# A change to a kernel

A Trainium2 kernel in raw Bass. Each change is traced through the code before it is run; then its result is given, and at the end why.

## The inputs

From the reference program:

~~~python
D_MODEL = 1024
BATCH = 1
SEQ = 256
DEPTH = 2
CHUNK = 64
N_MIXERS = 2
N_CONV_LAYERS = (DEPTH + 1) // 2
N_MLA_LAYERS = DEPTH // 2
CONV_WIDTH = 31
MLA_HEADS = 8
MLA_NOPE = 128
MLA_ROPE = 64
MLA_V = 128
MLA_Q_RANK = 384
MLA_KV_RANK = 256
ROPE_THETA = 10000.0
Q_BLOCK = 128
PEER_HEADS = 8
PEER_N_KEYS = 128
PEER_N_EXPERTS = PEER_N_KEYS * PEER_N_KEYS
PEER_D_QUERY = 256
PEER_TOPK = 16
PEER_TOKEN_BLOCK = 128
LN_EPS = 1e-5
RMS_EPS = 1e-6
DEEPNORM_ALPHA = (2 * DEPTH) ** 0.25
DEEPNORM_BETA = (8 * DEPTH) ** -0.25
kernel_name = 'hybrid_conv_mla_peer_deepnorm'
_drawn_inputs = setup_inputs
def setup_inputs(seed: int = 0) -> dict:
    key = jax.random.key(seed)
    ks = jax.random.split(key, 32)
    f32 = jnp.float32
    D, L, Lc, Lm = D_MODEL, DEPTH, N_CONV_LAYERS, N_MLA_LAYERS
    nrm = lambda k, shape, s: jax.random.normal(k, shape, f32) * s
    gain = lambda k, shape: 1.0 + 0.02 * jax.random.normal(k, shape, f32)
    x = jax.random.normal(ks[0], (BATCH, SEQ, D), f32)
    offsets = jax.random.randint(ks[1], (BATCH, 1), 0, 4096, dtype=jnp.int32)
    positions = offsets + jnp.arange(SEQ, dtype=jnp.int32)[None, :]
    return {
        'x': x,
        'positions': positions,
        'conv_w_in': nrm(ks[2], (Lc, D, 2 * D), D ** -0.5),
        'conv_b_in': nrm(ks[3], (Lc, 2 * D), 0.02),
        'conv_w_dw': nrm(ks[4], (Lc, CONV_WIDTH, D), CONV_WIDTH ** -0.5),
        'conv_b_dw': nrm(ks[5], (Lc, D), 0.02),
        'conv_ln_g': gain(ks[6], (Lc, D)),
        'conv_ln_b': nrm(ks[7], (Lc, D), 0.02),
        'conv_w_out': nrm(ks[8], (Lc, D, D), D ** -0.5 * DEEPNORM_BETA),
        'conv_b_out': nrm(ks[9], (Lc, D), 0.02),
        'mla_w_in': nrm(ks[10], (Lm, D, MLA_Q_RANK + MLA_KV_RANK + MLA_ROPE), D ** -0.5),
        'mla_q_norm': gain(ks[11], (Lm, MLA_Q_RANK)),
        'mla_kv_norm': gain(ks[12], (Lm, MLA_KV_RANK)),
        'mla_w_uq': nrm(ks[13], (Lm, MLA_Q_RANK, MLA_HEADS * (MLA_NOPE + MLA_ROPE)), MLA_Q_RANK ** -0.5),
        'mla_w_uk': nrm(ks[14], (Lm, MLA_KV_RANK, MLA_HEADS * MLA_NOPE), MLA_KV_RANK ** -0.5),
        'mla_w_uv': nrm(ks[15], (Lm, MLA_KV_RANK, MLA_HEADS * MLA_V), MLA_KV_RANK ** -0.5 * DEEPNORM_BETA),
        'mla_w_out': nrm(ks[16], (Lm, MLA_HEADS * MLA_V, D), (MLA_HEADS * MLA_V) ** -0.5 * DEEPNORM_BETA),
        'peer_w_q': nrm(ks[17], (L, D, PEER_HEADS * PEER_D_QUERY), D ** -0.5),
        'peer_sub_keys': nrm(ks[18], (L, 2, PEER_N_KEYS, PEER_D_QUERY // 2), (PEER_D_QUERY // 2) ** -0.5),
        'peer_u': nrm(ks[19], (L, PEER_N_EXPERTS, D), D ** -0.5),
        'peer_v': nrm(ks[20], (L, PEER_N_EXPERTS, D), DEEPNORM_BETA),
        'ln1_g': gain(ks[21], (L, D)),
        'ln1_b': nrm(ks[22], (L, D), 0.02),
        'ln2_g': gain(ks[23], (L, D)),
        'ln2_b': nrm(ks[24], (L, D), 0.02),
    }
def setup_inputs(seed=0):
    import zlib
    import numpy as np
    out = dict(_drawn_inputs(seed))
    spreads = {}
    factors = {'mla_q_norm': 8.0, 'mla_kv_norm': 8.0}
    for name, (base, spread) in spreads.items():
        noise = np.random.default_rng([zlib.crc32(name.encode()), seed]).standard_normal(out[name].shape)
        drawn = base * np.exp(spread * noise) if base else spread * noise
        out[name] = __import__('jax').numpy.asarray(drawn.astype(out[name].dtype))
    for name, factor in factors.items():
        out[name] = (out[name] * factor).astype(out[name].dtype)
    return out
~~~

## The kernel

This version passes the check below. Parts that the changes do not touch are left out, as marked.

~~~python
from contextlib import ExitStack
import concourse.bass as bass
from concourse import mybir
F32 = mybir.dt.float32
F32R = mybir.dt.float32r
F16 = mybir.dt.float16
I32 = mybir.dt.int32
U32 = mybir.dt.uint32
ACT = mybir.ActivationFunctionType
ALU = mybir.AluOpType
AX = mybir.AxisListType
P = 128
D = 1024
T = 256
HALVES = T // P
KD = D // P
DEPTH = 2
# ... lines 18 to 20 left out
TAPS = 31
# ... lines 22 to 32 left out
PRODUCTS = 6
GROUPS = 4
WARM_START, WARM_X, WARM_NORM, WARM_SILU = 10, 4, 16, 7
PER_GROUP = KD // GROUPS
# ... lines 37 to 43 left out
PH = 8
NKEYS = 128
TOPK = 16
HP = 2 * PH
LOWEST = -3.0e38
RING = 3
RAW = 4
BANKS = 4
EARLY = 39
PAIRS = (NKEYS - 1 - EARLY) // 2
CHOSEN_AT = 37
EXP_AT = 28
PICK_LOWS = (31, 37)
TOP_LOWS = {3 * _i: 2 + 4 * _i for _i in range(1, 8)}
# ... lines 58 to 78 stand in the diff
ANGLES_AT = (16, 24, 32, 40)
TRIG_AT = 64
WEIGHTS_AT = (107, 111, 115)
STREAM = [("conv_in", 2 * KD), ("conv_out", KD), ("wq0", HP), ("u0", NKEYS), ("v0", NKEYS),
          ("mla_in", KQ + KKV + 1), ("mla_out", KD), ("wq1", HP), ("u1", NKEYS), ("v1", NKEYS)]
FIRST, BLOCKS = {}, {}
_g = 0
for _name, _n in STREAM:
    FIRST[_name], BLOCKS[_name] = _g, _n
    _g += _n
# ... lines 89 to 91 left out
PROJECTED["u0"] = PROJECTED["wq0"] + HP - LEAD["wq0"]
PROJECTED["wq1"] = PROJECTED["u0"] + NKEYS
PROJECTED["u1"] = PROJECTED["wq1"] + HP - LEAD["wq1"]
PARTS = 2
PART = KD // PARTS
X_PARTS = 4
X_PART = KD // X_PARTS
SPLITS_BEFORE = [X_PARTS + HALVES * GROUPS + HALVES * PARTS * _n for _n in range(2 * DEPTH - 1)]
C_BIN, C_BDW, C_LNG, C_LNB, C_TAPS = 0, 2 * KD, 3 * KD, 4 * KD, 5 * KD
# ... lines 101 to 106 left out
COLUMNS = NKEYS - TAIL
FIRST_COLUMNS, LAST_COLUMNS = 2, 3
Y_CHUNKS = 4
GROW_FROM, GROW_EVERY = 71, 8
FAR = {}
def far(name, n, slot):
    FAR[FIRST[name] + n] = slot
for _n, _room in enumerate((91, 99, 107, 44, 52)):
    far("conv_out", RING + _n, _room)
for _n, _room in enumerate((64, 75, 83, 0)):
    far("wq0", _n, _room)
U_FAR, U_FAR_FROM = (40, 48, 56), 9
for _layer in range(DEPTH):
    for _i in range(U_FAR_FROM, EARLY):
        _k = (_i - U_FAR_FROM) % (len(U_FAR) + RING)
        if _k < len(U_FAR):
            far(f"u{_layer}", _i, U_FAR[_k])
V_FAR = (0, 8, 16, 24, 32, 40, 48, 56)
V_FAR_LATE = 64
for _layer in range(DEPTH):
    for _i in range(GROW_FROM, NKEYS + (LEAD["mla_in"] if _layer == 0 else 0)):
        _k = (_i - GROW_FROM) % (len(V_FAR) + RING)
        if _k < len(V_FAR):
            far(f"v{_layer}", _i, V_FAR[_k])
far("v0", NKEYS + 3, V_FAR_LATE)
for _n, _room in enumerate((74, 82, 90, 12, 100)):
# ... lines 133 to 143 stand in the diff
def last_high(c):
    n = c - FIRST["v0"] if c < FIRST["mla_in"] else c - FIRST["v1"]
    return min(_g - 1, c + RING + max(0, n - GROW_FROM + 1) // GROW_EVERY)
def a_after(c):
    v0 = FIRST["v0"] if c < FIRST["mla_in"] else FIRST["v1"]
    n = c - v0
# ... lines 150 to 152 left out
    elif n == before_last:
        blocks = range(n + RING, n + KD)
    elif n == COLUMNS - 1:
        blocks = range(before_last + KD, NKEYS)
    else:
        blocks = range(0)
    return [v0 + m for m in blocks]
def last_high_u(n):
    if n < PICK_LOWS[0] - RING:
        return n + RING + min(n // 6, RING)
    return n + RING + (2 if n < 30 else 1 if n < 35 else 0)
def bank_of(n):
    return (n + RING) % BANKS
# ... lines 166 to 171 stand in the diff
            u_rows, blocks, out):
    with ExitStack() as ctx:
        def sb(name, shape, dtype=F32):
            return ctx.enter_context(nc.sbuf_tensor(name, shape, dtype))
        def sem(name):
            return ctx.enter_context(nc.semaphore(name))
        big_at = -(-nc.sbuf_base // 32) * 32
        big = sb("big", [P, NKEYS, T])
        far_homes = nc.alloc_sbuf_tensor_at("far_homes", [P, NKEYS, T], F32R, offset=big_at)
        raw = sb("raw", [P, RAW, D])
        high = sb("high", [P, RING, D], F32R)
        low = sb("low", [P, RING, D], F32R)
        xT = sb("xT", [P, KD, 2, T], F32R)
        xT_high, xT_low = xT[:, :, 0, :], xT[:, :, 1, :]
        cross = sb("cross", [P, 2, T])
        x = sb("x", [P, HALVES, D])
        aux = sb("aux", [P, 3 * D])
        ident = sb("ident", [P, P])
        ones = sb("ones", [P, P])
        index2 = sb("index2", [P, BATCHES, 2, BATCH, 2], F16)
        gate2 = sb("gate2", [P, BATCHES, 2, BATCH, 2], F16)
        iota16 = sb("iota16", [P, P], F16)
        warm = sb("warm", [P, 4])
        stats = sb("stats", [P, 64])
# ... lines 196 to 214 stand in the diff
        value_gate = room(52, KD * T).rearrange("p (k t) -> p k t", k=KD)
        padded = room(14, KD * ROW).rearrange("p (k t) -> p k t", k=KD)
        conv = room(24, KD * T).rearrange("p (k t) -> p k t", k=KD)
        rows_n = room(32, HALVES * D).rearrange("p (h n) -> p h n", h=HALVES)
        row_stats = room(10, 64)
# ... lines 220 to 222 left out
        keysT = room(73, 2 * NKEYS).rearrange("p (s n) -> p s n", s=2)
        queryT = room(112, HP * T).rearrange("p (j t) -> p j t", j=HP)
        scores = room(96, HALVES * HP * NKEYS).rearrange("p (j n) -> p j n", n=NKEYS)
        top_v = room(80, HALVES * HP * TOPK)
        cand_v = room(84, HALVES * PH * TOPK)
        cand_i = room(85, HALVES * PH * TOPK, U32)
        in_wide, shift, keep = room(86, T, U32), room(87, T, U32), room(88, T, U32)
        rank1_u, rank2_u = room(89, T, U32), room(93, T, U32)
        top_u = room(90, HALVES * HP * TOPK, U32)
        rest = [room(92, NKEYS), room(95, NKEYS)]
        gate_sum = room(94, HALVES * PH)
        gate_inv = room(94, T)[:, P:P + HALVES * PH]
        gate_scaled = room(90, T)
        cands = room(112, HALVES * PH * CANDS).rearrange("p (j c) -> p j c", c=CANDS)
# ... lines 237 to 285 left out
        ln_in = [sem(f"ln_rows_in_{n}") for n in range(2 * DEPTH)]
# ... lines 287 to 326 left out
        hots_ok = sem("onehots_made")
# ... lines 328 to 360 left out
        picks_in = sem("side_choice_in")
        side_x_in = sem("side_tokens_in")
        side_in = [sem(f"side_rows_in_{n}") for n in range(SIDE_BUFS)]
        side_used = sem("side_rows_used")
# ... lines 365 to 368 left out
        columns_sum = sem("columns_summed")
        side_zero = sem("side_columns_cleared")
        out_ok = sem("output_stored")
        def batches_before(layer):
            return layer * BATCHES
# ... lines 374 to 384 stand in the diff
            return bank[:, 0:PER_GROUP * P].rearrange("p (k t) -> p k t", t=P)
        def row_bank(h, k):
            at = k % PART * P
            if k // PER_GROUP == GROUPS - 1:
                return y[:, 0, (PER_GROUP * h + k % PER_GROUP) * P:][:, 0:P]
            return work[:, 2 * h + k // PART, at:at + P]
        def row_group(h, g):
            if g == GROUPS - 1:
                return y[:, 0, PER_GROUP * h * P:PER_GROUP * (h + 1) * P]
            at = PER_GROUP * g % PART * P
            return work[:, 2 * h + PER_GROUP * g // PART, at:at + PER_GROUP * P]
        def tap(k, w):
            at = C_TAPS + k * TAPS + w
            return conv_p[:, at:at + 1]
        def spread_gates(b):
            q = b % 2
            return y[:, 2 * q:2 * q + 2, :].rearrange("p u n -> p (u n)").rearrange(
                "p (t e) -> p e t", e=NKEYS)
        def columns_bank(k):
            bank = y[:, k, :] if k < Y_CHUNKS else work[:, k - Y_CHUNKS, :]
            return bank[:, 0:2 * DT].rearrange("p (s t) -> p s t", s=2)
# ... lines 406 to 409 left out
        def _(sp):
            def load(name, c):
                slot = c % RAW
# ... lines 413 to 415 left out
                sp.dma_start(raw[:, slot, :], src[c - FIRST[name]]).then_inc(landed[slot], 16)
# ... lines 417 to 438 left out
            sp.wait_ge(x_ready[0], 2 * DEPTH)
            sp.dma_start(out[0], x[:, 0, :]).then_inc(out_ok, 16)
            for part in range(PARTS):
                cols = slice(part * D // PARTS, (part + 1) * D // PARTS)
                sp.wait_ge(x_ready[1], PARTS * (2 * DEPTH - 1) + part + 1)
                sp.dma_start(out[1][:, cols], x[:, 1, cols]).then_inc(out_ok, 16)
            sp.wait_ge(out_ok, 16 * (1 + PARTS))
        def make_low(eng, ops, c):
            slot = c % RAW
            eng.wait_ge(high_made, c + 1)
            ops.tensor_tensor(low_at(c), raw[:, slot, :], high_at(c).bitcast(F32),
                              ALU.subtract).then_inc(low_made[slot], 1)
        @block.gpsimd
        def _(pool):
# ... lines 453 to 457 left out
            nc.gpsimd.memset(ident[:], 0.0).then_inc(pool_fill, 1)
# ... lines 459 to 464 left out
            right = slice(D // 2, D)
            pool.wait_ge(high_made, 1)
            nc.gpsimd.tensor_tensor(low[:, 0, right], raw[:, 0, right], high[:, 0, right].bitcast(F32),
                                    ALU.subtract).then_inc(low_made[0], 1)
            low_stage(3, FIRST["conv_out"] + 1)
            for w in range(2, TAPS):
                pool.wait_ge(product_ok, w + 1)
                total, product = pool_sums[:, w % 2, :], products[:, w % PRODUCTS, :]
                if w >= 4:
                    pool.wait_ge(pool_step, w - 3)
                nc.gpsimd.tensor_tensor(total, products[:, w - 2, :] if w < 4 else total, product,
                                        ALU.add).then_inc(pool_step, 1)
            pool.wait_ge(pool_step, TAPS - 2)
            nc.gpsimd.tensor_tensor(conv[:, POOL_CHUNK, :], pool_sums[:, 0, :], pool_sums[:, 1, :],
                                    ALU.add).then_inc(pool_conv, 1)
            for c in OUT_LOWS_POOL:
                make_low(pool, nc.gpsimd, c)
            for layer in range(DEPTH):
                u0 = FIRST[f"u{layer}"]
                pool.wait_ge(block_used, end_of[f"wq{layer}"])
                nc.gpsimd.memset(xT[:, :, :, DT:T].bitcast(F32), 0.0).then_inc(side_zero, 1)
                for n in range(RING, PICK_LOWS[0]):
# ... lines 487 to 497 stand in the diff
                    if before >= SIDE_BUFS:
                        pool.wait_ge(side_used, before - SIDE_BUFS + 1)
                    rows, at = (u_rows, n) if n < SIDE_ROWS else (v_rows, n - SIDE_ROWS)
                    nc.gpsimd.indirect_dma_start(
                        out=side_rows[before % SIDE_BUFS], out_offset=None, in_=rows,
# ... lines 503 to 509 stand in the diff
                    nc.gpsimd.memset(mask, 0.0).then_inc(pool_fill, 1)
                    nc.gpsimd.memset(k_masked, 0.0).then_inc(consts, 1)
                    pool.wait_ge(pool_fill, 2)
                    nc.gpsimd.memset(mask[0:CHUNK, CHUNK:P], MASKED).then_inc(consts, 1)
                    nc.gpsimd.memset(mask[0:CHUNK, 3 * P - CHUNK:3 * P], MASKED).then_inc(consts, 1)
                    low_stage(FIRST["mla_out"] + RING, FIRST["wq1"] + LEAD["wq1"])
        @block.tensor
        def _(pe):
            def wait_low(c):
                pe.wait_ge(low_made[c % RAW], c // RAW + 1)
            def project_merged(layer, pair):
                first = FIRST[f"u{layer}"]
                c0 = first + EARLY + 2 * pair
                for c in (c0, c0 + 1):
# ... lines 524 to 527 left out
                    both = work[:, bank, 0:2 * DT].rearrange("p (s t) -> p s t", s=2)
                    w_high, w_low = high_at(c), low_at(c)
                    for k in range(KD):
                        cols = slice(k * P, (k + 1) * P)
# ... lines 532 to 595 left out
            def lead(name, norm, h, blocks, width, out_, turn=False):
                rows = slice(h * P, (h + 1) * P)
# ... lines 598 to 621 left out
            def combine_block(a_slot, c, start, stop, halves=range(HALVES), sides=range(2)):
                w_high, w_low = high_at(c), low_at(c)
                for h in halves:
                    rows = slice(h * P, (h + 1) * P)
                    for n, (a, v) in enumerate(((xT_high, w_high), (xT_high, w_low), (xT_low, w_high))):
                        for m in sides:
                            mm = nc.tensor.matmul(y[:, 2 * h + m, :], a[:, a_slot, rows],
# ... lines 629 to 633 left out
            def columns_wide(c, slot, k, start):
                nc.tensor.matmul(columns_bank(k), high_at(c)[:, k * P:(k + 1) * P], xT[:, slot, :, 0:DT],
                                 start=start, stop=False)
            def columns_narrow(c, slot, k, stop):
                return nc.tensor.matmul(columns_bank(k)[:, 0, :], low_at(c)[:, k * P:(k + 1) * P],
                                        xT_high[:, slot, 0:DT], start=False, stop=stop)
            def combine_columns(c, slot, chunks, start):
                for k in chunks:
                    columns_wide(c, slot, k, start)
                for k in chunks:
                    mm = columns_narrow(c, slot, k, False)
                return mm
            def add_columns(h, m):
                tokens = range(h * P, min(DT, (h + 1) * P))
                for k in range(Y_CHUNKS * m, Y_CHUNKS * (m + 1)):
                    at = k % Y_CHUNKS * P
# ... lines 650 to 657 stand in the diff
                        wait_block(n)
                    mm = part(n, (1,), (0,))
                    if norm % 2 == 1 and i == 0:
                        pe.wait_ge(selector_ok, norm // 2 + 1)
                        pe.wait_ge(side_used, 2 * SIDE_ROWS * (norm // 2 + 1))
                        add_sides(0)
                        add_columns(1, 0)
                mm.then_inc(y_left, 1)
                for i, n in enumerate(blocks):
                    if i == turn_after and norm < 2 * DEPTH - 1:
# ... lines 668 to 719 left out
            for c, k in enumerate(PE_CHUNKS):
                pe.wait_ge(glu_ok, k + 1)
                pe.wait_ge(diag_in[c], 16 * DIAG_LOADS)
                for w in range(TAPS):
                    mm = nc.tensor.matmul(y[:, c, 0:T], diagonals[:, c, w * P:(w + 1) * P],
                                          padded[:, k, w:w + T], start=(w == 0), stop=(w == TAPS - 1))
                    if c == 1 and w == ROWS_AT:
# ... lines 727 to 729 left out
                        for n in range(SHARED):
                            rows = to_rows(n)
                        rows.then_inc(rows_mm, 1)
# ... lines 733 to 756 left out
            for layer in range(DEPTH):
                if layer == 1:
# ... lines 759 to 784 left out
                    def att_scores(h):
                        if h >= 2:
                            pe.wait_ge(att_m, h - 1)
                        for q in range(HALVES):
                            n = (q + 1) * P
                            cols = slice(q * P, q * P + n)
                            rows = slice(q * P, (q + 1) * P)
# ... lines 792 to 889 left out
                def spread(b):
                    before = batches_before(layer)
                    pe.wait_ge(hots_ok, before + b + 1)
                    if b >= 2:
                        pe.wait_ge(gated, before + b - 1)
                        pe.wait_ge(placed, before + b - 1)
# ... lines 896 to 910 left out
                pe.wait_ge(gated, batches_before(layer + 1))
                pe.wait_ge(placed, batches_before(layer + 1))
# ... lines 913 to 915 left out
                def wait_both(c):
                    wait_low(c)
                    pe.wait_ge(a_low, c + 1 - first + NKEYS * layer)
# ... lines 919 to 921 left out
                pe.wait_ge(emptied, PROJECTED[f"u{layer}"] + NKEYS)
                for c in range(first, first + FIRST_COLUMNS):
                    combine_columns(c, (c - first) % KD, range(Y_CHUNKS, KD), c == first).then_inc(block_used, 1)
                last = first + COLUMNS - LAST_COLUMNS
# ... lines 926 to 942 left out
        def _(act):
# ... lines 944 to 947 left out
            def make_high(c):
                assert c == rounded[0]
                rounded[0] += 1
                slot = c % RAW
                act.wait_ge(landed[slot], 16 * (c // RAW + 1))
                if c in USED_BEFORE:
                    act.wait_ge(block_used, USED_BEFORE[c])
                A(high_at(c), raw[:, slot, :], ACT.Copy).then_inc(high_made, 1)
            def highs_to(c):
                for n in range(rounded[0], c + 1):
                    make_high(n)
# ... lines 959 to 964 left out
            def ln_rows(n, rows=None):
                for r in rows or range(LN_ROWS[n]):
                    act.dma_start(aux[:, r * D:(r + 1) * D],
                                  ln_par[n, r:r + 1, :].to_broadcast([P, D])).then_inc(ln_in[n], 16)
# ... lines 969 to 999 left out
            A(high[:, 0, left], raw[:, 0, left], ACT.Copy).then_inc(first_high, 1)
            round_x(1)
            act.wait_ge(landed[0], 16)
            A(high[:, 0, right], raw[:, 0, right], ACT.Copy).then_inc(high_made, 1)
# ... lines 1004 to 1007 left out
            A(high[:, 1, left], raw[:, 1, left], ACT.Copy).then_inc(second_high, 1)
            act.wait_ge(landed[1], 16)
            A(high[:, 1, right], raw[:, 1, right], ACT.Copy).then_inc(high_made, 1)
# ... lines 1011 to 1073 left out
            for layer in range(DEPTH):
                if layer == 1:
                    g0 = FIRST["mla_in"]
                    def rms(part, h, rank):
                        n = HALVES * part + h
                        A(lat_sq[:, 0:rank], y[:, 2 * h + part, 0:rank], ACT.Square,
                          accum_out=rms_sum[:, n:n + 1]).then_inc(rms_sq, 1)
# ... lines 1081 to 1106 left out
                    def exps(h):
                        act.wait_ge(att_m, h + 1)
                        for q in range(HALVES):
                            cols = slice(q * P, q * P + (q + 1) * P)
                            n = 4 * (h % 2) + q
                            mm = A(probs[:, h % 2, cols], probs[:, h % 2, cols], ACT.Exp,
                                   bias=att_st[:, n:n + 1], scale=SCALE,
                                   accum_out=att_st[:, 8 + n:9 + n])
# ... lines 1115 to 1152 left out
                for c in range(full, end_of[wq]):
# ... lines 1154 to 1157 left out
                    A(cross[:, n % 2, :], work[:, c % RING, T:2 * T], ACT.Copy).then_inc(query_cross_ok, 1)
                    highs_to(c + RING)
                u0 = FIRST[f"u{layer}"]
                act.wait_ge(block_used, u0 + 1)
                make_high(u0 + RING)
# ... lines 1163 to 1166 left out
                def gelu(n):
                    A(hid[:, n, :], work[:, bank_of(n), 0:DT], ACT.Gelu).then_inc(emptied, 1)
                def gelu_pair(pair):
                    n, here = EARLY + 2 * pair, gated_tokens(pair)
                    banks = work[:, pair_banks(pair)]
                    act.wait_ge(sum_ok, PAIRS * layer + pair + 1)
                    if here < DT:
                        A(hid[:, n:n + 2, here:DT], banks[:, :, here:DT], ACT.Gelu)
                    A(banks[:, :, 0:here], banks[:, :, 0:here], ACT.Gelu).then_inc(late_ok, 1)
                def copy_cross(pair):
# ... lines 1177 to 1183 stand in the diff
                for n in range(EARLY):
                    if n == EXP_AT:
                        act.wait_ge(expo_in, layer + 1)
                        A(cand_v, cand_v, ACT.Exp).then_inc(expo_ok, 1)
                    gelu(n)
                    if n + 1 < EARLY:
                        act.wait_ge(block_used, u0 + n + 2)
# ... lines 1191 to 1196 stand in the diff
                    A(hid[:, done:, b * BATCH:(b + 1) * BATCH], spread_gates(b)[:, done:, :],
                      ACT.Copy, scale=1.0 / GATE_SCALE).then_inc(placed, 1)
                for pair in range(PAIRS):
                    n = u0 + EARLY + 2 * pair
                    act.wait_ge(block_used, n + 2)
                    copy_cross(pair)
                    if pair + 1 == PAIRS:
# ... lines 1204 to 1210 stand in the diff
                    if pair + 1 < PAIRS:
                        split_after(n + 2)
                def mla_weights(n):
                    js = slice(4 * n, 4 * n + 4)
                    act.wait_ge(a_low, 106)
# ... lines 1216 to 1220 left out
                for c in range(v0 + 1, v0 + RING):
                    a_hi(c)
                act.wait_ge(block_used, u0 + NKEYS)
                last = work[:, bank_of(NKEYS - 1), 0:DT]
                A(last, last, ACT.Gelu).then_inc(late_ok, 1)
                make_high(u0 + NKEYS - 1 + RING)
# ... lines 1227 to 1230 left out
                act.wait_ge(emptied, PROJECTED[f"u{layer}"] + NKEYS)
                end = end_of[f"v{layer}"]
                for c in range(v0, end - TAIL):
# ... lines 1234 to 1238 left out
                    if c == v0 + SIDE_GELU_AT:
                        act.wait_ge(side_used, SIDE_ROWS * (2 * layer + 1))
                        A(side_hid[:], side_hid[:], ACT.Gelu).then_inc(side_gelu, 1)
                    if layer == 0 and c - v0 in WEIGHTS_AT:
                        mla_weights(WEIGHTS_AT.index(c - v0))
                    if c == end - TAIL - LAST_COLUMNS:
                        for k in range(KD):
                            if k < KD - 1:
                                act.wait_ge(columns_done, (KD - 1) * layer + k + 1)
                            else:
                                act.wait_ge(block_used, end - TAIL)
                            A(yT[:, k, :], columns_bank(k)[:, 1, :], ACT.Copy).then_inc(columns_low, 1)
# ... lines 1251 to 1263 left out
        def _(dve):
            V = nc.vector
            count = [0]
            def step(ins):
                count[0] += 1
                ins.then_inc(v_step, 1)
                dve.wait_ge(v_step, count[0])
# ... lines 1271 to 1278 left out
            def layer_norm(n, h, end, bias_in=False, left=False):
                xs, ys = x[:, h, :], y[:, 2 * h:2 * h + 2, :].rearrange("p b n -> p (b n)")
                sides = [slice(m * D // 2, (m + 1) * D // 2) for m in range(2)]
                def add(cols):
# ... lines 1283 to 1291 left out
                def scale(cols):
                    V.scalar_tensor_tensor(xs[:, cols], xs[:, cols], stats[:, 32 + h:33 + h],
                                           aux[:, D:2 * D][:, cols], ALU.mult,
                                           ALU.add).then_inc(x_ready[h], 1)
# ... lines 1296 to 1306 left out
                else:
                    dve.wait_ge(block_used, end)
# ... lines 1309 to 1311 left out
                V.tensor_scalar(stats[:, 28 + h:29 + h], stats[:, 25 + 2 * h:26 + 2 * h], LN_EPS,
                                None, ALU.add).then_inc(var_ok, 1)
# ... lines 1314 to 1324 left out
            def split_xT(n, h):
                for part in range(PARTS):
                    dve.wait_ge(xT_hi_ok, SPLITS_BEFORE[n] + PARTS * h + part + 1)
                    at = (slice(None), slice(PART * part, PART * (part + 1)), slice(h * P, (h + 1) * P))
                    V.tensor_tensor(xT_low[at],
                                    work[:, 2 * h + part, :].rearrange("p (k t) -> p k t", t=P),
                                    xT_high[at].bitcast(F32), ALU.subtract).then_inc(xT_lo_ok, 1)
            def select(layer):
# ... lines 1333 to 1353 left out
                rows = HALVES * PH
# ... lines 1355 to 1412 left out
                V.tensor_tensor(chosen[:, 2, :].rearrange("p (j k) -> p j k", k=TOPK), cv,
                                gate_inv.unsqueeze(2).to_broadcast(shape),
                                ALU.mult).then_inc(chosen_ok, 1)
# ... lines 1416 to 1418 left out
            def make_onehots(layer, b):
                q, before = b % 2, batches_before(layer)
                if b >= 2:
                    dve.wait_ge(spread_ok, before + b - 1)
                each = iota16[:].unsqueeze(1).to_broadcast([P, 2 * BATCH, NKEYS])
                step(V.tensor_tensor(
                    in_pairs(onehots[:, q, 1:3].rearrange("p q n -> p (q n)")),
                    each.rearrange("p t (n d) -> p t n d", d=2),
                    index2[:, b].rearrange("p s t d -> p (s t) d").unsqueeze(2).to_broadcast(pairs),
                    ALU.is_equal))
            def scale_onehots(layer, b):
# ... lines 1430 to 1435 left out
                ins.then_inc(hots_ok, 1)
            def gate(layer, b):
                before = batches_before(layer)
                done = EARLY + 2 * PAIR_OF[b]
                dve.wait_ge(placed, before + b + 1)
                dve.wait_ge(emptied, PROJECTED[f"u{layer}"] + done)
                here = hid[:, 0:done, b * BATCH:(b + 1) * BATCH]
                V.scalar_tensor_tensor(here, spread_gates(b)[:, 0:done, :], 1.0 / GATE_SCALE, here,
                                       ALU.mult, ALU.mult).then_inc(gated, 1)
            def add_cross(layer, pair):
                dve.wait_ge(cross_ok, PAIRS * layer + pair + 1)
                sums = work[:, pair_banks(pair), 0:DT]
                V.tensor_tensor(sums, sums, cross[:, :, 0:DT], ALU.add).then_inc(sum_ok, 1)
            def late(layer, pair):
                n, here = EARLY + 2 * pair, gated_tokens(pair)
                dve.wait_ge(late_ok, (PAIRS + 1) * layer + pair + 1)
                dve.wait_ge(placed, batches_before(layer) + here // BATCH)
                V.tensor_tensor(hid[:, n:n + 2, 0:here], work[:, pair_banks(pair), 0:here],
                                hid[:, n:n + 2, 0:here], ALU.mult).then_inc(emptied, 2)
            def late_last(layer):
                n = NKEYS - 1
                dve.wait_ge(late_ok, (PAIRS + 1) * (layer + 1))
# ... lines 1458 to 1467 stand in the diff
                low_stage(u0 + PICK_LOWS[1], u0 + CHOSEN_AT + 3)
                dve.wait_ge(chosen_mm, layer + 1)
                twice = [P, BATCHES, BATCH, 2]
                def by_batch(ap):
                    return ap.rearrange("p (b t) -> p b t", t=BATCH).unsqueeze(3).to_broadcast(twice)
                step(V.tensor_scalar(gate_scaled[:, 0:DT], y[:, 1, 0:DT], GATE_SCALE, None, ALU.mult))
                V.tensor_copy(gate2[:, :, 1], by_batch(gate_scaled[:, 0:DT]))
                for s in range(2):
                    step(V.tensor_copy(index2[:, :, s], by_batch(y[:, 0, s * T:s * T + DT])))
                step(V.tensor_tensor(gate2[:, :, 0], by_batch(gate_scaled[:, 0:DT]), gate2[:, :, 1],
                                     ALU.subtract))
                low_stage(u0 + CHOSEN_AT + 3, u0 + EARLY + 1)
                for b in range(2):
                    make_onehots(layer, b)
                    scale_onehots(layer, b)
                    low_stage(u0 + EARLY + b + 1, u0 + EARLY + b + 2)
                low_stage(u0 + EARLY + 3, u0 + EARLY + 4)
                for pair in range(PAIRS):
                    n, b = EARLY + 2 * pair, BATCH_OF.get(pair)
                    more = b is not None and b + 2 < BATCHES
# ... lines 1488 to 1502 stand in the diff
                V.tensor_tensor(xT_low[:, n % KD, 0:DT], hid[:, n, :], xT_high[:, n % KD, 0:DT].bitcast(F32),
                                ALU.subtract).then_inc(a_low, 1)
            def combine(layer):
                v0, end = FIRST[f"v{layer}"], end_of[f"v{layer}"]
                for n in range(1, RING):
                    a_lo(layer, n)
                late_last(layer)
# ... lines 1510 to 1545 stand in the diff
                        angles(ANGLES_AT.index(c - v0 + RING))
                    if c == end - TAIL - LAST_COLUMNS:
                        for k in range(KD):
                            dve.wait_ge(columns_low, KD * layer + k + 1)
                            V.tensor_tensor(yT[:, k, :], columns_bank(k)[:, 0, :], yT[:, k, :],
                                            ALU.add).then_inc(columns_sum, 1)
                    for next_block in a_after(c):
                        a_lo(layer, next_block - v0)
                    low_stage(done, last_high(c) + 1)
                    done = last_high(c) + 1
                low_stage(done, end)
                done = max(done, end)
                if layer + 1 < DEPTH:
                    low_stage(done, FIRST["mla_in"] + 4)
            def angles(stage):
                big_half = 1.5 * 2.0 ** 23
                if stage == 0:
                    dve.wait_ge(mla_par_in, 16 * 2)
                    step(V.tensor_copy(angle, pos_i))
                    step(V.tensor_scalar(angle, angle, mla_p[:, M_FREQ:M_FREQ + 1], None, ALU.mult))
                    step(V.tensor_scalar(turns, angle, 0.15915494309189535, big_half, ALU.mult, ALU.add))
# ... lines 1567 to 1575 left out
                else:
                    spare = turns_hi
# ... lines 1578 to 1580 left out
                    V.tensor_scalar(turns, spare, -1.0, 1.5707963267948966, ALU.mult,
                                    ALU.add).then_inc(ang_ok, 1)
# ... lines 1583 to 1603 left out
            def glu(k):
                dve.wait_ge(emptied, k + 1)
                V.scalar_tensor_tensor(padded[:, k, PAD:PAD + T], work[:, 2 * k % BANKS, 0:T],
                                       conv_p[:, C_BIN + k:C_BIN + k + 1], value_gate[:, k, :],
                                       ALU.add, ALU.mult).then_inc(glu_ok, 1)
# ... lines 1609 to 1625 left out
            def next_tap(lane):
# ... lines 1627 to 1630 left out
                total = total_of(lane, n)
                done[lane] += 1
                if w == TAPS - 1 and k != SHARED:
                    dve.wait_ge(v_step, count[0])
                    tap_sum(k, w, total, start, conv[:, k, :]).then_inc(conv_done, 1)
# ... lines 1636 to 1649 left out
            V.tensor_tensor(conv[:, SHARED, :], conv[:, SHARED, :], total_of(0, 2),
                            ALU.add).then_inc(conv_done, 1)
# ... lines 1652 to 1654 left out
            for g in range(GROUPS):
                if g != 1:
                    dve.wait_ge(rows_mm, max(g, 1))
                for h in range(HALVES):
                    last = measure_rows(h, g)
            step(last)
            for h in range(HALVES):
                last = V.bn_aggr(row_stats[:, 48 + 2 * h:50 + 2 * h], row_stats[:, 24 * h:24 * h + 24])
            step(last)
            V.tensor_scalar(row_stats[:, 52:54], row_stats[:, 49:52:2], LN_EPS, None,
                            ALU.add).then_inc(cvar_ok, 1)
            dve.wait_ge(cstd_ok, 1)
            step(V.reciprocal(row_stats[:, 56:58], row_stats[:, 54:56]))
            for h in range(HALVES):
                for g in (0, 2, 3):
                    rows, n = (work[:, 2 * h, :], PART) if g == 0 else (row_group(h, g), PER_GROUP)
                    cols = slice(PER_GROUP * g * P, (PER_GROUP * g + n) * P)
                    last = V.tensor_scalar(rows_n[:, h, cols], rows,
                                           row_stats[:, 48 + 2 * h:49 + 2 * h], row_stats[:, 56 + h:57 + h],
                                           ALU.subtract, ALU.mult)
                    if g != 2:
                        last.then_inc(norm_ok, 1)
            def conv_low(h, g):
                dve.wait_ge(xT_hi_ok, X_PARTS + GROUPS * h + g + 1)
                at = (slice(None), slice(PER_GROUP * g, PER_GROUP * (g + 1)), slice(h * P, (h + 1) * P))
# ... lines 1680 to 1696 left out
            for layer in range(DEPTH):
                if layer == 1:
# ... lines 1699 to 1702 left out
                    def key_rows(h):
                        step(invert(1, h))
                        V.tensor_scalar(lat_rows[:, h, LEAD_COLS:], y[:, 2 * h + 1, 0:KV_RANK],
                                        rms_inv[:, 2 + h:3 + h], None, ALU.mult).then_inc(kv_rows_ok, 1)
# ... lines 1707 to 1739 left out
                    for q in range(4):
                        rows = slice(32 * q, 32 * (q + 1))
                        last = V.tensor_copy(k_masked[rows, q % 2, :], k_turned[rows, 0, :])
# ... lines 1743 to 1746 left out
                    def maxima(h):
# ... lines 1748 to 1754 left out
                        V.tensor_scalar(att_st[:, n:n + 2], att_st[:, 20:22], -SCALE, None,
                                        ALU.mult).then_inc(att_m, 1)
                    def normalise(h):
# ... lines 1758 to 1762 left out
                        V.tensor_scalar(probs[:, h % 2, P:3 * P], probs[:, h % 2, P:3 * P],
                                        att_st[:, 25:26], None, ALU.mult).then_inc(att_p, 1)
# ... lines 1765 to 1786 left out
                n, end = 2 * layer, end_of[("conv_out", "mla_out")[layer]]
# ... lines 1788 to 1801 left out
                for c in range(full, end_of[wq]):
                    dve.wait_ge(query_cross_ok, (HP - LEAD[wq]) * layer + c - full + 1)
                    V.tensor_tensor(queryT[:, c - FIRST[wq], :], work[:, c % RING, 0:T],
                                    cross[:, (c - full) % 2, :], ALU.add).then_inc(emptied, 1)
# ... lines 1806 to 1809 left out
                n, end = 2 * layer + 1, end_of[f"v{layer}"]
# ... lines 1811 to 1821 left out
    for _ in range(2):
# ... lines 1823 to 1827 left out
def kernel(x, positions, conv_w_in, conv_b_in, conv_w_dw, conv_b_dw, conv_ln_g, conv_ln_b,
# ... lines 1829 to 1844 left out
    def moving(w):
        n = w.shape[1]
        rows = w.reshape(KD, P, n).transpose(1, 0, 2).reshape(P, KD * n // D, D)
# ... lines 1848 to 1916 left out
~~~

## The check

Each version is built for the chip and then run in the instruction-level simulator with its race detector on. The run must end, and the outputs must be finite and agree with the reference within bounds. A version can fail by a data race, a semaphore race, a deadlock, NaN or inf, wrong values, a read of memory that it has not written, or a refusal by the build. The simulator fills memory that was never written with NaN and refuses most reads of bytes that still belong to an earlier tile. The race detector takes semaphore waits and drains, with what follows from them, as order. Queue order serves between TensorE's matmuls and transposes, except in the row-tile case below; on another engine it does not order a compute instruction's write after an earlier compute instruction's read, whatever the distance. It also counts as data races, when nothing orders them, two engines on one PSUM bank and 32-partition quadrant, reads included; two matmuls from different row tiles of one tiling mode into one bank and quadrant; and two Pool instructions in which different Q7 cores both read or both write the same 16 partitions, the cores being counted from each operand's start partition. A wait on an engine's compute instruction covers its earlier compute instructions. Most reads of SBUF or PSUM bytes last written under another tensor's name are refused, padding included.

## Change 1, to the kernel above

~~~diff
--- before.py
+++ after.py
@@ -58,21 +58,35 @@
 TALL, WIDE = 4, 4
 CANDS = TALL * TOPK + (TOPK - TALL) * WIDE
 BATCH = 8
-SIDE = 32
+SETS = ((32, 4),)
+SIDE = sum(_n for _n, _ in SETS)
 DT = T - SIDE
-SIDE_AT = P - SIDE
-SIDE_GROUPS = P // SIDE
-SIDE_ROWS = PH * TOPK // SIDE_GROUPS
-SIDE_BUFS = 3
-SIDE_DOTS_AT = {2 + _d * 7 // 4: _d for _d in range(SIDE_ROWS)}
-SIDE_GELU_AT = 58
-SIDE_SUMS_AT = {60 + _d * 7 // 4: _d for _d in range(SIDE_ROWS)}
+SIDE_ROOM = NKEYS * DT // T
+SET_ROWS = [PH * TOPK // _groups for _, _groups in SETS]
+SET_ENDS = [sum(SET_ROWS[:_i + 1]) for _i in range(len(SETS))]
+SET_AT = [P - sum(_n for _n, _ in SETS[:_i + 1]) for _i in range(len(SETS))]
+SIDE_GROUPS = sum(_groups for _, _groups in SETS)
+SIDE_ROWS = sum(SET_ROWS)
+SIDE_BUFS = (NKEYS - SIDE_ROOM) // 4 - len(SETS)
+MINE = 64 if SET_AT[-1] < 96 else 96
 BATCHES = DT // BATCH
-DENSE = 8
-PAIR_OF = [_b if _b < DENSE else DENSE + (_b - DENSE) * 7 // 4 for _b in range(BATCHES)]
+PAIR_OF = [_b * (PAIRS - 1) // (BATCHES - 1) for _b in range(BATCHES)]
 BATCH_OF = {_pair: _b for _b, _pair in enumerate(PAIR_OF)}
+POOL_LOWS_FROM = 6
+EARLY_DOTS = 30
+DOT_PAIRS = {}
+for _d in range(EARLY_DOTS):
+    DOT_PAIRS.setdefault(8 + _d * (PAIRS - 9) // (EARLY_DOTS - 1), []).append(_d)
+V_DOTS = SIDE_ROWS - EARLY_DOTS
+SIDE_DOTS_AT = {2 + _d * 7 // 4: EARLY_DOTS + _d for _d in range(V_DOTS)}
+SIDE_GELU_AT = max(SIDE_DOTS_AT) + 3
+SIDE_STEP = (114 - SIDE_GELU_AT - 2) / SIDE_ROWS
+SIDE_SUMS_AT = {SIDE_GELU_AT + 2 + int(_d * SIDE_STEP): _d for _d in range(SIDE_ROWS)}
 GATE_SCALE = 2.0 ** 15
 assert EARLY + 2 * PAIRS == NKEYS - 1 and PAIR_OF[-1] < PAIRS
+assert len(BATCH_OF) == BATCHES and len(SIDE_SUMS_AT) == SIDE_ROWS
+def set_of(d):
+    return next(i for i, end in enumerate(SET_ENDS) if d < end)
 OUT_EARLY = (12, 15, 19)
 OUT_HIGHS = (3, 4, 5, 6, 7, 8, 8, 8)
 OUT_LAG, OUT_WHOLE, OUT_TURN = 2, 2, 3
@@ -133,11 +147,18 @@
     far("mla_out", RING + _n, _room)
 for _n, _room in enumerate((112, 120, 0, 20)):
     far("wq1", _n, _room)
+SPARE = {FIRST[f"u{_layer}"] + _i for _layer in range(DEPTH) for _i in range(EARLY + RING, NKEYS, RING + 1)}
 OUT_LOWS_POOL = [FIRST["conv_out"] + _n for _n in (1, 2, 3, 4, 5, 7)]
-USED_BEFORE = {}
+USED_BEFORE, RING_SLOT = {}, {}
 _last = {}
 for _c in range(_g):
-    _home = ("far", FAR[_c]) if _c in FAR else _c % RING
+    if _c in FAR:
+        _home = ("far", FAR[_c])
+    elif _c in SPARE:
+        _home = "spare"
+    else:
+        _home = min(range(RING), key=lambda slot: _last.get(slot, slot - RING))
+        RING_SLOT[_c] = _home
     if _home in _last and (_c not in FAR or _last[_home] >= _c - 2 * (len(V_FAR) + RING)):
         USED_BEFORE[_c] = _last[_home] + 1
     _last[_home] = _c
@@ -166,6 +187,8 @@
 def pair_banks(pair):
     first = bank_of(EARLY + 2 * pair)
     return slice(first, first + 2)
+def hots_before(pair):
+    return min(BATCHES, 2 + sum(p < pair for p in PAIR_OF))
 def gated_tokens(pair):
     return BATCH * sum(p <= pair for p in PAIR_OF)
 def program(nc, x_rows, x_cols, positions, conv_par, diag, mla_par, ln_par, keys, w_uq, w_uk, w_uv,
@@ -196,19 +219,22 @@
         mla_p = sb("mla_p", [P, MLA_COLS])
         picks = sb("picks", [P, 2, SIDE_ROWS])
         side_hid = sb("side_hid", [P, SIDE_ROWS])
-        yT = sb("yT", [P, KD, DT])
+        spare_at = -(-nc.sbuf_base // 32) * 32
+        columns = sb("columns", [P, 2 * D])
+        spare = nc.alloc_sbuf_tensor_at("spare", [P, 2, D], F32R, offset=spare_at)
+        yT = columns[:, 0:KD * DT].rearrange("p (k t) -> p k t", t=DT)
         work = ctx.enter_context(nc.psum_tensor("work", [P, 4, 512], F32))
         y = ctx.enter_context(nc.psum_tensor("y", [P, 4, 512], F32))
         def room(slot, width, dtype=None):
             flat = big[:].rearrange("p b t -> p (b t)")[:, slot * T:slot * T + width]
             return flat if dtype is None else flat.bitcast(dtype)
         hid = room(0, NKEYS * DT).rearrange("p (b t) -> p b t", t=DT)
-        side_x = room(112, D)
+        side_x = [room(SIDE_ROOM + 4 * n, D) for n in range(len(SETS))]
         side_sum = side_x
-        side_rows = [room(116 + 4 * n, D) for n in range(SIDE_BUFS)]
+        side_rows = [room(SIDE_ROOM + 4 * (len(SETS) + n), D) for n in range(SIDE_BUFS)]
         own_picks = room(127, 2 * P).rearrange("p (s k) -> p s k", s=2)
         pick_ids = picks[:, 0, :].bitcast(I32)
-        selector = cross[:, 0, 0:P]
+        selector = [cross[:, 0, n * P:(n + 1) * P] for n in range(len(SETS))]
         iota = room(126, P)
         xT_in = room(0, KD * T).rearrange("p (k t) -> p k t", k=KD)
         conv_p = room(8, CONV_COLS)
@@ -374,11 +400,15 @@
         def high_at(c):
             if c in FAR:
                 return far_homes[:, FAR[c]:FAR[c] + 4, :].rearrange("p b t -> p (b t)")
-            return high[:, c % RING, :]
+            if c in SPARE:
+                return spare[:, 0, :]
+            return high[:, RING_SLOT[c], :]
         def low_at(c):
             if c in FAR:
                 return far_homes[:, FAR[c] + 4:FAR[c] + 8, :].rearrange("p b t -> p (b t)")
-            return low[:, c % RING, :]
+            if c in SPARE:
+                return spare[:, 1, :]
+            return low[:, RING_SLOT[c], :]
         def group_bank(h, g):
             bank = ((work[:, 0, :], y[:, 2, :], work[:, 1, :], y[:, 3, :]),
                     (work[:, 2, :], work[:, 0, :], work[:, 3, :], work[:, 1, :]))[h][g]
@@ -487,11 +517,16 @@
                     if n not in TOP_LOWS.values():
                         make_low(pool, nc.gpsimd, u0 + n)
                 pool.wait_ge(own_picked, layer + 1)
-                for g in range(SIDE_GROUPS):
-                    at = slice(SIDE * g, SIDE * (g + 1))
-                    nc.gpsimd.dma_start(picks[at], own_picks[SIDE_AT:P, :, SIDE_ROWS * g:SIDE_ROWS * (g + 1)]
-                                        ).then_inc(picks_in, 16)
-                    nc.gpsimd.dma_start(side_x[at], x[SIDE_AT:P, 1, :]).then_inc(side_x_in, 16)
+                for i, (n, groups) in enumerate(SETS):
+                    mine, rows, end_row = slice(SET_AT[i], SET_AT[i] + n), SET_ROWS[i], SET_ENDS[i]
+                    for g in range(groups):
+                        at = slice(n * g, n * (g + 1))
+                        nc.gpsimd.dma_start(picks[at, :, end_row - rows:end_row],
+                                            own_picks[mine, :, rows * g:rows * (g + 1)]).then_inc(picks_in, 16)
+                for i, (n, groups) in enumerate(SETS):
+                    for g in range(groups):
+                        at = slice(n * g, n * (g + 1))
+                        nc.gpsimd.dma_start(side_x[i][at], x[SET_AT[i]:SET_AT[i] + n, 1, :]).then_inc(side_x_in, 16)
                 pool.wait_ge(picks_in, 16 * SIDE_GROUPS * (layer + 1))
                 def gather(n):
                     before = 2 * SIDE_ROWS * layer + n
@@ -503,7 +538,14 @@
                         in_offset=bass.IndirectOffsetOnAxis(ap=pick_ids[:, at:at + 1], axis=0),
                         element_offset=layer * NKEYS * NKEYS * D
                     ).then_inc(side_in[before % SIDE_BUFS], 16)
-                for n in range(2 * SIDE_ROWS):
+                for n in range(SIDE_BUFS):
+                    gather(n)
+                for pair in range(POOL_LOWS_FROM, PAIRS):
+                    pool.wait_ge(hots_ok, batches_before(layer) + hots_before(pair))
+                    make_low(pool, nc.gpsimd, u0 + EARLY + 2 * pair + 4)
+                    for d in DOT_PAIRS.get(pair - 1, ()):
+                        gather(d + SIDE_BUFS)
+                for n in range(EARLY_DOTS + SIDE_BUFS - len(DOT_PAIRS.get(PAIRS - 1, ())), 2 * SIDE_ROWS):
                     gather(n)
                 if layer == 0:
                     pool.wait_ge(block_used, end_of["mla_in"])
@@ -650,8 +692,9 @@
                     nc.tensor.matmul(y[0:len(tokens), 2 * h + m, at:at + P],
                                      yT[:, k, tokens[0]:tokens[-1] + 1], ident[:], start=False, stop=False)
             def add_sides(m):
-                nc.tensor.matmul(y[:, 2 + m, :], selector, side_sum[:, m * 512:(m + 1) * 512],
-                                 start=False, stop=False)
+                for pick, total in zip(selector, side_sum):
+                    nc.tensor.matmul(y[:, 2 + m, :], pick, total[:, m * 512:(m + 1) * 512],
+                                     start=False, stop=False)
             def combine_second_half(part, norm, blocks, turn_after, wait_block=None):
                 for i, n in enumerate(blocks):
                     if wait_block is not None:
@@ -1177,7 +1220,7 @@
                     A(cross[:, :, 0:DT], work[:, pair_banks(pair), DT:2 * DT], ACT.Copy).then_inc(cross_ok, 1)
                 def split_after(c):
                     act.wait_ge(block_used, c + 1)
-                    make_high(c + RING)
+                    highs_to(min(c + RING + 1, u0 + NKEYS - 1 + RING - 1) if c > u0 + EARLY else c + RING)
                 v0 = FIRST[f"v{layer}"]
                 def a_hi(c):
                     A(xT_high[:, (c - v0) % KD, 0:DT], hid[:, c - v0, :], ACT.Copy).then_inc(a_high, 1)
@@ -1191,6 +1234,7 @@
                         highs_to(u0 + last_high_u(n + 1))
                 act.wait_ge(chosen_ok, layer + 1)
                 split_after(u0 + EARLY)
+                make_high(u0 + EARLY + RING + 1)
                 def place(b):
                     done = EARLY + 2 * PAIR_OF[b]
                     act.wait_ge(spread_ok, batches_before(layer) + b + 1)
@@ -1204,7 +1248,7 @@
                         act.wait_ge(gated, batches_before(layer + 1))
                         act.wait_ge(xT_free, layer + 1)
                         a_hi(v0)
-                    make_high(n + 1 + RING)
+                    highs_to(min(n + 2 + RING, u0 + NKEYS + RING - 2))
                     if pair in BATCH_OF:
                         place(BATCH_OF[pair])
                     gelu_pair(pair)
@@ -1458,10 +1502,19 @@
                 dve.wait_ge(placed, batches_before(layer + 1))
                 V.tensor_tensor(hid[:, n, :], work[:, bank_of(n), 0:DT], hid[:, n, :],
                                 ALU.mult).then_inc(emptied, 1)
+            def rows_of(n):
+                dve.wait_ge(side_in[n % SIDE_BUFS], 16 * (n // SIDE_BUFS + 1))
+                return side_rows[n % SIDE_BUFS]
+            def side_dot(layer, d):
+                rows = rows_of(2 * SIDE_ROWS * layer + d)
+                if d == 0:
+                    dve.wait_ge(side_x_in, 16 * SIDE_GROUPS * (layer + 1))
+                V.scalar_tensor_tensor(rows, rows, 1.0, side_x[set_of(d)], ALU.mult, ALU.mult,
+                                       accum_out=side_hid[:, d:d + 1]).then_inc(side_used, 1)
             def gate_blocks(layer):
                 u0 = FIRST[f"u{layer}"]
                 dve.wait_ge(chosen_ok, layer + 1)
-                mine = slice(SIDE_AT, P)
+                mine = slice(MINE, P)
                 V.scalar_tensor_tensor(own_picks[mine, 0, :].bitcast(I32), chosen[mine, 0, P:T], float(NKEYS),
                                        chosen[mine, 1, P:T], ALU.mult, ALU.add)
                 V.tensor_copy(own_picks[mine, 1, :], chosen[mine, 2, P:T]).then_inc(own_picked, 1)
@@ -1488,15 +1541,17 @@
                     add_cross(layer, pair)
                     if pair + 1 == PAIRS:
                         a_lo(layer, 0)
-                    make_low(dve, V, u0 + n + 4)
+                    if pair < POOL_LOWS_FROM:
+                        make_low(dve, V, u0 + n + 4)
                     if b is not None:
                         gate(layer, b)
+                    for d in DOT_PAIRS.get(pair, ()):
+                        side_dot(layer, d)
                     late(layer, pair)
-                    if more:
-                        make_onehots(layer, b + 2)
                     if pair + 1 < PAIRS:
                         make_low(dve, V, u0 + n + 5)
                     if more:
+                        make_onehots(layer, b + 2)
                         scale_onehots(layer, b + 2)
             def a_lo(layer, n):
                 dve.wait_ge(a_high, n + NKEYS * layer + 1)
@@ -1510,36 +1565,27 @@
                 make_low(dve, V, v0 + RING - 1)
                 done = v0 + RING
                 before = 2 * SIDE_ROWS * layer
-                step(V.memset(selector, 0.0))
-                for g in range(SIDE_GROUPS):
-                    at = slice(SIDE * g, SIDE * (g + 1))
-                    last = V.tensor_copy(selector[at, SIDE_AT:P], ident[at, at])
+                for i, (n, groups) in enumerate(SETS):
+                    step(V.memset(selector[i], 0.0))
+                    last = V.tensor_reduce(selector[i][:, SET_AT[i]:SET_AT[i] + n],
+                                           ident[:].rearrange("p (g t) -> p t g", t=n), AX.X, ALU.add)
                 last.then_inc(selector_ok, 1)
-                def rows_of(n):
-                    dve.wait_ge(side_in[n % SIDE_BUFS], 16 * (n // SIDE_BUFS + 1))
-                    return side_rows[n % SIDE_BUFS]
-                def side_dot(d):
-                    rows = rows_of(before + d)
-                    if d == 0:
-                        dve.wait_ge(side_x_in, 16 * SIDE_GROUPS * (layer + 1))
-                    V.scalar_tensor_tensor(rows, rows, 1.0, side_x, ALU.mult, ALU.mult,
-                                           accum_out=side_hid[:, d:d + 1]).then_inc(side_used, 1)
                 def side_weighted(d):
-                    n = before + SIDE_ROWS + d
+                    n, total = before + SIDE_ROWS + d, side_sum[set_of(d)]
                     weight = side_hid[:, d:d + 1]
                     if d == 0:
                         dve.wait_ge(side_gelu, layer + 1)
                         step(V.tensor_tensor(side_hid[:], side_hid[:], picks[:, 1, :], ALU.mult))
                     rows = rows_of(n)
                     dve.wait_ge(side_used, n)
-                    if d == 0:
-                        V.tensor_scalar(side_sum, rows, weight, None, ALU.mult).then_inc(side_used, 1)
+                    if d == 0 or d in SET_ENDS:
+                        V.tensor_scalar(total, rows, weight, None, ALU.mult).then_inc(side_used, 1)
                     else:
-                        V.scalar_tensor_tensor(side_sum, rows, weight, side_sum, ALU.mult,
+                        V.scalar_tensor_tensor(total, rows, weight, total, ALU.mult,
                                                ALU.add).then_inc(side_used, 1)
                 for c in range(v0, end - TAIL):
                     if c - v0 in SIDE_DOTS_AT:
-                        side_dot(SIDE_DOTS_AT[c - v0])
+                        side_dot(layer, SIDE_DOTS_AT[c - v0])
                     if c - v0 in SIDE_SUMS_AT:
                         side_weighted(SIDE_SUMS_AT[c - v0])
                     if layer == 0 and c - v0 + RING in ANGLES_AT:
~~~

### Trace

1. The hunks in order.
 - Constants: `SETS`, `SIDE_ROOM`, `SIDE_BUFS`, `MINE`, a new `PAIR_OF`, `DOT_PAIRS`, and new v-phase slots for dots and sums.
 - Block homes: `SPARE`, `RING_SLOT`, `USED_BEFORE`.
 - `hots_before` is a new helper.
 - SBUF: `yT` becomes a view of `columns`, with `spare` at the same bytes; `side_x`, `side_sum` and `selector` become lists.
 - `high_at`/`low_at` get a spare branch.
 - Pool: picks and side_x DMAs are regrouped; lows and gathers are interleaved over the pairs (`hots_ok`, `side_used`, `side_in`).
 - Tensor: `add_sides` loops over sets.
 - Scalar: highs run one block further ahead.
 - Vector: `side_dot` moves into the pair loop, `make_onehots` moves after the `make_low` of `u0 + n + 5`, and `selector` is built by a reduce.

2. Constants by hand. `PAIRS` = (127-39)//2 = 44. `SIDE` = 32, `DT` = 224, `SIDE_ROOM` = 128*224/256 = 112, `SET_ROWS` = [32], `SET_AT` = [96], `SIDE_GROUPS` = 4, `SIDE_BUFS` = 16//4-1 = 3, `MINE` = 96, `BATCHES` = 28. These equal the old values, so `side_x` stays at room 112 and the row buffers at 116, 120 and 124.
 `SIDE_SUMS_AT` runs from 8 to 8+int(31*3.3125) = 110, with distinct keys. The printed asserts hold.

3. `PAIR_OF` = `_b * 43 // 27`: b=0 gives 0, b=1 gives 1, b=2 gives 3, b=14 gives 22, b=26 gives 41, b=27 gives 43. All 28 are distinct. The old formula gave 8 + 19*7//4 = 41 for b=27. So the last batch now falls on pair 43, which is `PAIRS - 1`. What runs specially on that pair is taken in step 9.

4. Homes. With `_last.get(slot, slot - RING)`, the first blocks take slots 0, 1, 2, which matches the literal `high[:, 0, ...]` and `high[:, 1, ...]`. Spare blocks are u0+42, 46, ..., 126. Block 43 takes block 39's slot, 44 takes 40's, 45 takes 41's, and 46 reuses the spare of 42, so the distance is four. 127 takes 123's slot, v0 takes 124's, v0+1 takes 125's and v0+2 takes 127's. `USED_BEFORE` follows, and a low waits `high_made`, so low slots inherit the order. This closes.

5. `spare` against `columns`: 2*1024 floats each, while `yT` uses 1792. Is a stale name read? `spare[:, 0]` is written by `make_high` and `spare[:, 1]` by `make_low` before the tensor engine reads them. `yT` is written by the scalar copy before the vector add reads it in the v phase, after block 126 has been used. The names alternate with a fresh write each time.
 Space: the printed tensors other than `mla_p` (its width is left out) came to 223,648 bytes and now come to 224,672, against 229,376 for 224 KiB. The true remainder cannot be formed, and the growth is 1 KiB.

6. Pool gathers. 0..2 go first. In the loop, pairs 6..43 issue `d+3` for `DOT_PAIRS[pair-1]`. `DOT_PAIRS` keys are 8 + d*35//29, from 8 (d=0) to 43 (d=29), one dot each. So d=0..28 gives gathers 3..31, and the tail starts at 30+3-1 = 32. The sequence has no gap. Gather d+3 waits `side_used` d+1, which dot d on pair-1 supplies. Dot 3 at pair 11 needs gather 3, issued at Pool iteration 9. This closes.

7. The Pool wait `hots_before(pair)` = min(28, 2 + batches on earlier pairs). The vector engine has made that many at the end of pair-1, since each `more` pair makes b+2. Pool's low n+4 also needs its high, which `split_after(n + 2)` of the previous pair supplies. This closes.

8. Scalar highs. At pair p, `highs_to(n+5)` follows `block_used` n+2, and n+5 reuses the home of n+1. `split_after(n+2)` reaches n+6. The last pair, n = u0+125, is capped at u0+129, so `make_high(u0 + NKEYS - 1 + RING)` = u0+130 meets its assert.

9. The last pair on ScalarE. Under `if pair + 1 == PAIRS:` the order is `act.wait_ge(gated, batches_before(layer + 1))`, the `xT_free` wait, `a_hi(v0)`, then `highs_to(...)`, and only then `if pair in BATCH_OF: place(BATCH_OF[pair])`. For layer 0 the wait asks `gated` ≥ 28. Is 28 reachable before `place(27)`?
 `gated` rises once per `gate(layer, b)`, and `gate` begins with `dve.wait_ge(placed, before + b + 1)`. For b=27 that is `placed` ≥ 28. `placed` rises once per `place`, in batch order. Before pair 43 the scalar engine has issued places for b=0..26, so `placed` = 27. The 28th is `place(27)` at pair 43, behind the wait for `gated` 28. So `gated` stops at 27.

10. Does another increment break the cycle? The printed `then_inc(gated, 1)` is only in `gate`, and `then_inc(placed, 1)` only in `place`. The waits on PE, `pe.wait_ge(gated, batches_before(layer + 1))` and the `placed` one, treat 28 per layer as the full count, which agrees.
 VectorE closes the cycle a second time. On pair 43 it runs `add_cross`, then `a_lo(layer, 0)`, which waits `a_high` for block v0, before it reaches `gate(layer, 27)`. `a_hi(v0)` on ScalarE stands behind the `gated` wait. So the scalar engine waits for `gated` 28 and the vector engine waits for `a_high`; neither moves, and `place(27)` would be needed as well.
 Under the old table the last batch sat on pair 41, and both its place and its gate came before the wait at pair 43. The scalar queue is strict FIFO in the Trainium skill's PSUM page, so the later `place` cannot pass the blocked wait.

11. Remaining places. `selector` via `tensor_reduce` of `ident` viewed as `p t g` sums over g and gives a one at t = p mod 32 in columns 96..127, as the old copies did. Its write follows a stepped memset, so it is ordered. `side_dot` in the pair loop touches rooms 112..127 and `side_hid`, apart from `hid` in 0..111; in layer 0 `side_hid` has no earlier reader. None of these precedes the block in step 9 with a certain fault.

12. Weighing. The space growth and unseen lines are only possible faults. The cycle of steps 9 and 10 is certain on every schedule, in layer 0 at the last pair, with nothing found to fail before it. The forecast is that the run stops there, with ScalarE on `gated` and VectorE on `a_high`.

Verdict before the run: it deadlocks (chance of passing: 3 in 100).

### Result

The version deadlocked.

~~~text
DeadlockException: Deadlock detected!
simulate(): machine quiescent with 6 timeline(s) still parked — deadlock:
  Core 0: ACT waits for DVE, DVE waits for ACT.
  Core 0: ACT is stuck at I-16610 (EventSemaphore, just before kernel.py:1226): hidden_gated (Sem172) is 27 and must be >= 28. DVE I-20636 (TensorScalarPtr, kernel.py:1487) would add 1, but comes 2 instructions after I-20633, where DVE is stuck; 28 more instructions would add to it.
  Core 0: DVE is stuck at I-20633 (TensorTensor, kernel.py:1558): a_high_made (Sem135) is 0 and must be >= 1. ACT I-16611 (Activation, kernel.py:1226) would add 1, but comes 1 instruction after I-16610, where ACT is stuck; 255 more instructions would add to it.
  Core 0: SP is stuck at I-580 (EventSemaphore, just before kernel.py:446): high_made (Sem104) is 170 and must be >= 171. ACT I-16622 (Activation, kernel.py:998) would add 1, but comes 8 instructions after I-16610, where ACT is stuck; 411 more instructions would add to it.
  Core 0: PL is stuck at I-2245 (RegisterMove, just before kernel.py:536): side_rows_used (Sem210) is 29 and must be >= 30. DVE I-20638 (TensorScalarPtr, kernel.py:1512) would add 1, but comes 3 instructions after I-20633, where DVE is stuck; 98 more instructions would add to it.
  Core 0: PE is stuck at I-6967 (EventSemaphore, just before kernel.py:677): hidden_gated (Sem172) is 27 and must be >= 28. DVE I-20636 (TensorScalarPtr, kernel.py:1487) would add 1, but comes 2 instructions after I-20633, where DVE is stuck; 28 more instructions would add to it.
~~~

## Trying a fix

Steps 9 and 10 found it: ACT I-16610 needs `hidden_gated` 28 and sees 27, while DVE I-20633 needs `a_high_made` 1 and sees 0. `place(27)` and `gate(layer, 27)` must leave pair 43; the new `PAIR_OF` put them there. SP, PL and PE wait behind this cycle.

~~~diff
--- before.py
+++ after.py
@@ -71,5 +71,5 @@
 MINE = 64 if SET_AT[-1] < 96 else 96
 BATCHES = DT // BATCH
-PAIR_OF = [_b * (PAIRS - 1) // (BATCHES - 1) for _b in range(BATCHES)]
+PAIR_OF = [_b * (PAIRS - 2) // (BATCHES - 1) for _b in range(BATCHES)]
 BATCH_OF = {_pair: _b for _b, _pair in enumerate(PAIR_OF)}
 POOL_LOWS_FROM = 6
@@ -84,5 +84,5 @@
 SIDE_SUMS_AT = {SIDE_GELU_AT + 2 + int(_d * SIDE_STEP): _d for _d in range(SIDE_ROWS)}
 GATE_SCALE = 2.0 ** 15
-assert EARLY + 2 * PAIRS == NKEYS - 1 and PAIR_OF[-1] < PAIRS
+assert EARLY + 2 * PAIRS == NKEYS - 1 and PAIR_OF[-1] < PAIRS - 1
 assert len(BATCH_OF) == BATCHES and len(SIDE_SUMS_AT) == SIDE_ROWS
 def set_of(d):
~~~

The table becomes `_b * 42 // 27`: 28 distinct pairs, the last one 42. Both `place(27)` and `gate(layer, 27)` then precede the waits of pair 43, in both layers, and the batches stay evenly spread. `hots_before` and `gated_tokens` follow the table. Sizes do not change. The remaining risk is the v phase, which the run never reached: the reduced `selector`, `yT` over `spare`, and left-out lines on the tensor engine. Chance of passing: 80 in 100.

The patched version passed the check.

The run confirms that the cycle is gone and that the v phase completes in both layers; the patched version was not run on a chip. The patch cures the fault and keeps the rest of the change; batch 27 moves from pair 43 to 42, and some other batches also move one pair earlier, such as 7 (11 to 10) and 14 (22 to 21). "Must leave pair 43" is too strong: putting `place` before the `gated` wait and `gate` before `a_lo(layer, 0)` would also break the cycle. The tightened assert was not tested alone.

## Why change 1 failed

The rule comes from the code and the message: an increment queued behind a wait that needs it never fires. Before the change the formula put the last batch on pair 8 + 19*7//4 = 41, ahead of the last pair's waits.

A chip would hang too (not run): the waits are real semaphores, and the Trainium skill's PSUM page calls the ScalarE and VectorE queues strict FIFO.

The trace in hindsight. The forecast was right, by the true cause. Step 9 decided it, from the batch table of step 3; step 10 adds the `a_lo` wait.

Step 5's 223,648 bytes holds with the 16 bytes of `warm` rounded up to 32, the step that `-(-nc.sbuf_base // 32) * 32` also rounds to: the bare printed shapes without `mla_p` add up to 223,632, and to 224,656 after the change. The growth of 1,024 bytes stands. That step rested on the left-out width of `mla_p`; the result settles the doubt, since the kernel built and ran.

Step 6's dot count agrees with the message: `side_rows_used` is 29 at the stop, with dot 29 due on pair 43. The pass of the patched version bears out steps 4 to 8 and 11 as far as the check reaches.

To carry over. When a schedule table is respaced so that its last entry moves to the final loop trip, read that trip's special branch on every engine: a wait there for the full count must not precede the work of that last entry, and neither may a wait for something that another engine does only after such a wait.
